# A change to a kernel

A Trainium2 kernel in raw Bass. Each change is traced through the code before it is run; then its result is given, and at the end why.

## The inputs

From the reference program:

~~~python
D_MODEL = 1024
BATCH = 1
SEQ = 2048
DEPTH = 1
D_MIX = D_MODEL
D_ATTN = D_MIX // 2
D_POOL = D_MIX - D_ATTN
HEAD_DIM = 64
N_Q_HEADS = D_ATTN // HEAD_DIM
N_KV_HEADS = 2
Q_PER_KV = N_Q_HEADS // N_KV_HEADS
D_KV = N_KV_HEADS * HEAD_DIM
WINDOW = 128
BLOCK = 128
N_BUCKETS = 32
MAX_DISTANCE = 128
POOL_WINDOWS = (2, 4, 8, 16)
N_POOL_GROUPS = len(POOL_WINDOWS)
POOL_GROUP = D_POOL // N_POOL_GROUPS
D_IN = 2 * D_ATTN + 2 * D_KV + 2 * D_POOL
EPS = 1e-6
NEG = -1e30
D_A = D_MODEL
D_B = D_MODEL
D_MIX_2 = D_A + D_B
N_GROUPS_A = 8
N_HEADS_B = 8
HEAD_DIM_B = D_B // N_HEADS_B
CHUNK = 128
SHORT_CONV = 3
FILTER_EMB = 33
FILTER_HIDDEN = 64
DECAY_TARGET = 1e-2
FAST_DECAY_PCT = 0.3
SLOW_DECAY_PCT = 1.5
D_IN_2 = 4 * D_A + 3 * D_B
_drawn_inputs = setup_inputs
def setup_inputs(seed=0):
    out = dict(first_inputs(seed))
    for name, value in second_inputs(seed + 1).items():
        if name != "x":
            out[name + "_2"] = value
    return out
def setup_inputs(seed=0):
    import zlib
    import numpy as np
    out = dict(_drawn_inputs(seed))
    spreads = {}
    factors = {'attn_sink': 8.0,
     'conv_b_2': 200.0,
     'filt_w1_2': 179.26,
     'filt_b1_2': 200.0,
     'filt_freq1_2': 200.0,
     'filt_w2_2': 168.854,
     'filt_b2_2': 200.0,
     'filt_freq2_2': 200.0,
     'filt_w3_2': 164.152,
     'filt_b3_2': 200.0,
     'filt_freq3_2': 200.0,
     'filt_w_out_2': 157.571,
     'sgu_norm_w_2': 11.095,
     'sgu_norm_b_2': 27.904,
     'sgu_b_2': 5.165,
     'conv_w_2': 2.972,
     'hyena_skip_2': 3.103}
    for name, (base, spread) in spreads.items():
        noise = np.random.default_rng([zlib.crc32(name.encode()), seed]).standard_normal(out[name].shape)
        drawn = base * np.exp(spread * noise) if base else spread * noise
        out[name] = __import__('jax').numpy.asarray(drawn.astype(out[name].dtype))
    for name, factor in factors.items():
        out[name] = (out[name] * factor).astype(out[name].dtype)
    return out
~~~

## The kernel

This version passes the check below. Parts that the changes do not touch are left out, as marked.

~~~python
import math
from contextlib import ExitStack
import concourse.bass as bass
import numpy as np
from concourse import mybir
F32 = mybir.dt.float32
F32R = mybir.dt.float32r
ALU = mybir.AluOpType
ACT = mybir.ActivationFunctionType
AX_X = mybir.AxisListType.X
P = 128
D = 1024
S = 2048
# ... lines 14 to 828 left out
CH = 256
NCH = D // CH
# ... lines 831 to 1628 left out
def long_convolution(nc, A, CC, HP, KX, M, PS, kept, L, gx_d, u_d, ya_d, yb_d):
    with ExitStack() as ctx:
# ... lines 1631 to 1658 left out
        LAST = 2 * NCH - 1
# ... lines 1660 to 1677 left out
        def lag_of(cc):
            return 2 if cc == NCH - 1 else 1
# ... lines 1680 to 1700 left out
        au_done = sem("au_done")
        ut_done = sem("ut_done")
# ... lines 1703 to 1721 left out
        def _(sp):
# ... lines 1723 to 1739 left out
            def gate_half(n):
                ug, half = n // 2, n % 2
                if ug == LAST:
                    sp.wait_ge(kgen_done, 16 * NCH)
# ... lines 1744 to 1758 left out
            for cc in range(NCH):
# ... lines 1760 to 1762 left out
                if cc + 1 < NCH:
                    if cc + 2 < NCH:
# ... lines 1765 to 1792 left out
            sp.wait_ge(ya_stored[0], 16 * NCH)
        @block.gpsimd
        def _(g):
            for kq in range(16, 16 * NCH):
# ... lines 1797 to 1799 left out
        def _(s):
# ... lines 1801 to 1844 left out
            inputs_out(1)
            for cc in range(NCH):
                for p in range(16):
                    n = 16 * cc + p
                    bank, ks = banks_of(n)[0], KS[:, p % 3]
                    s.wait_ge(kf_done, n + 1)
                    if n >= 3:
                        s.wait_ge(pm_done, n - 2)
                    for to in range(2):
                        s.activation(ks[HID * to:HID * to + HID, 0], PS[0:HID, bank, :], ACT.Copy).then_inc(ks_done, 1)
                    for to in range(2):
                        s.activation(ks[HID * to:HID * to + HID, 1], PS[HID:P, bank, :], ACT.Copy,
                                     scale=1.0 - 2.0 * to).then_inc(ks_done, 1)
                    if p == 0:
                        s.wait_ge(ks_done, ks_count(n) - 1)
                        s.activation(ks[0:1, 1, 0:CH], PS[HID:HID + 1, bank, 0:CH], ACT.Copy, scale=-1.0).then_inc(ks_done, 1)
                    if p >= lag_of(cc):
                        inverse_out(n - lag_of(cc))
                    if p:
                        if cc + 1 < NCH:
                            absolute(n + 15)
                        elif p in (12, 13):
                            s.wait_ge(au_done, 64)
                            features_high(s, kept, L, p - 12, 1)
                if cc + 1 == NCH:
                    s.wait_ge(uf_done, 64)
                    inverse_out(16 * cc + 14)
                    weights_high(s, kept, L, 0)
                    weights_high(s, kept, L, 1)
                    inverse_out(16 * cc + 15)
                    s.wait_ge(pm_done, 64)
                    weights_high(s, kept, L, 2)
                    skip(2 * cc)
                    weights_high(s, kept, L, 3)
                    skip(2 * cc + 1)
                    for n in range(4, W_EARLY):
                        weights_high(s, kept, L, n)
                    continue
                absolute(16 * cc + 31)
                for n in range(16 * cc + 16 - lag_of(cc), 16 * cc + 16):
                    inverse_out(n)
                skip(2 * cc)
                inputs_out(2 * cc + 2)
                inputs_out(2 * cc + 3)
                skip(2 * cc + 1)
        @block.vector
        def _(v):
            v.memset(ONES, 1.0).then_inc(ones_set, 1)
            def weighted(kq):
                cc, j = kq // 16, kq % 16
                v.wait_ge(kgen_done, kq + 1)
                if cc:
                    v.wait_ge(decay_in[kq % 4], 16 * ((kq - 16) // 4 + 1))
                else:
                    v.wait_ge(decay_done, 2 * kq + 2)
                if j == 0 and cc >= 2:
                    v.wait_ge(ia_done, 8 * (cc - 1))
                out = KB[cc % 2][:, 512 * j:512 * j + 512]
                v.tensor_tensor(out.rearrange("p (c x) -> p x c", x=2), PS[:, sample_bank(kq), :].rearrange("p (x c) -> p x c", x=2),
                                DEC[kq % 4].rearrange("p (x c) -> p x c", x=2), ALU.mult).then_inc(k_weighted, 1)
            def summed(kq):
                cc, j = kq // 16, kq % 16
                if j:
                    v.wait_ge(kabs_done, kq + 1)
                    if j > 1:
                        v.wait_ge(kabs_added, 15 * cc + j - 1)
                    v.tensor_tensor(KSUM, KSUM, KABS[j % 2], ALU.add).then_inc(kabs_added, 1)
            def filter_turned(cc, groups):
                for g in groups:
                    n = 16 * cc + g
                    if g == 0:
                        v.wait_ge(kabs_done, 16 * cc + 16)
                    v.wait_ge(ak_done, n + 1)
                    v.transpose(KTC[cc % 2][:, 16 * g:16 * g + 16], PS[:, n % 4, :]).then_inc(kt_done, 1)
            def inputs_turned(ug):
                ct = ug % 2
                for g in range(4):
                    n = 4 * ug + g
                    v.wait_ge(au_done, 2 * n + 2)
                    if g == 0 and ct == 0 and ug:
# ... lines 1925 to 1934 stand in the diff
                v.wait_ge(l1_done, cc + 1)
                for ct in range(2):
                    v.tensor_scalar(RL[:, cc % 2, ct:ct + 1], PS[:, 6 + ct, 0:1], 1e-6, None, ALU.add).then_inc(l1_read, 1)
                v.wait_ge(l1_read, 2 * cc + 2)
                v.reciprocal(RL[:, cc % 2], RL[:, cc % 2]).then_inc(rl_done, 1)
            def gate(ug):
                cc = ug // 2
                v.wait_ge(rl_done, cc + 1)
                v.wait_ge(skipped, ug + 1)
                gu = gated(ug).rearrange("p (m i) -> p i m", i=32)
                for q in range(4):
                    v.wait_ge(ia_done, 4 * ug + q + 1)
                    v.scalar_tensor_tensor(out=gu[:, 8 * q:8 * q + 8], in0=PS[:, 4 + q, :].rearrange("p (i m) -> p i m", m=64),
                                           scalar=RL[:, cc % 2, ug % 2:ug % 2 + 1], in1=gu[:, 8 * q:8 * q + 8],
                                           op0=ALU.mult, op1=ALU.add).then_inc(yc_done, 1)
            def gate_product(ug):
                v.wait_ge(yc_done, 4 * ug + 4)
                for half in range(2):
                    if ug == LAST:
                        v.wait_ge(gx_last_in, 32)
                    else:
                        v.wait_ge(gx_in[half], 16 * (ug + 1))
                    part = gated(ug)[:, 1024 * half:1024 * half + 1024]
                    ins = v.tensor_tensor(part, part, gate_part(2 * ug + half), ALU.mult).then_inc(gx_used, 1)
                v.wait_ge(gx_used, 2 * ug + 2)
                v.sem_inc(ya_done, 1)
            for kq in range(16):
                weighted(kq)
                if kq > 1:
                    summed(kq - 2)
            filter_turned(0, range(0, 1))
            summed(14)
            filter_turned(0, range(1, 2))
            summed(15)
            filter_turned(0, range(2, 16))
            norm(0)
            inputs_turned(0)
            inputs_turned(1)
            for cc in range(NCH):
                for p in range(16):
                    n = 16 * cc + p
                    u, ks = PS[:, banks_of(n)[1], :], KS[:, p % 3]
                    v.wait_ge(uf_done, n + 1)
                    v.wait_ge(ks_done, ks_count(n))
                    if n:
                        v.wait_ge(y_done, n)
                    v.tensor_tensor(PM[:, 0], u, ks[:, 0], ALU.mult)
                    v.tensor_tensor(PM[0:HID, 1], u[HID:P], ks[0:HID, 1], ALU.mult)
                    v.tensor_tensor(PM[HID:P, 1], u[0:HID], ks[HID:P, 1], ALU.mult).then_inc(pm_done, 1)
                    v.wait_ge(pm_done, n + 1)
                    v.tensor_tensor(UTB[:, p], PM[:, 0].rearrange("p (y c) -> p y c", y=2),
                                    PM[:, 1].rearrange("p (y c) -> p y c", y=2), ALU.subtract).then_inc(y_done, 1)
                    if cc + 1 < NCH:
                        weighted(n + 16)
                        if p >= 2:
                            summed(n + 14)
                    elif p in (13, 14):
                        features_low(v, kept, L, p - 13, 1)
                if cc + 1 == NCH:
                    weights_low(v, kept, L, 0)
                    weights_low(v, kept, L, 1)
                    outputs_turned(2 * cc)
                    weights_low(v, kept, L, 2)
                    outputs_turned(2 * cc + 1)
                    weights_low(v, kept, L, 3)
                    gate(2 * cc)
                    gate_product(2 * cc)
                    gate(2 * cc + 1)
                    gate_product(2 * cc + 1)
                    for n in range(4, W_EARLY):
                        weights_low(v, kept, L, n)
                    continue
                if cc + 1 < NCH:
                    filter_turned(cc + 1, range(0, 1))
# ... lines 2009 to 2018 stand in the diff
                if cc + 1 < NCH:
                    inputs_turned(2 * cc + 2)
                gate_product(2 * cc)
                if cc + 1 < NCH:
                    inputs_turned(2 * cc + 3)
                gate(2 * cc + 1)
                gate_product(2 * cc + 1)
        @block.tensor
        def _(t):
            h3 = H3.rearrange("p (m i) -> p i m", i=32)
            u16 = UIN.rearrange("p (k i) -> p i k", i=16)
            def generate(kq):
                cc, j = kq // 16, kq % 16
                if j == 0:
                    if cc:
                        t.wait_ge(chunk_in[cc % 2], 32 * ((cc + 1) // 2))
                    else:
                        t.wait_ge(kept.first_in, 64)
                if kq >= 16:
                    t.wait_ge(k_weighted, kq)
                elif kq >= 2:
                    t.wait_ge(k_weighted, kq - 1)
                if j == 0 and cc >= 2:
                    t.wait_ge(yc_done, 8 * (cc - 1))
                if j == 0 and cc:
                    t.wait_ge(l1_read, 2 * cc)
                for x in range(2):
                    for d in range(2):
                        p = slice(HID * d, HID * d + HID)
                        ins = t.matmul(PS[p, sample_bank(kq), CH * x:CH * x + CH], h3[p, 2 * j + x], WOC[cc % 2][p],
                                       start=True, stop=True)
                ins.then_inc(kgen_done, 1)
            def filter_first(cc):
                t.wait_ge(k_weighted, 16 * cc + 16)
                if cc:
                    t.wait_ge(pm_done, 16 * cc)
                for g in range(16):
                    n = 16 * cc + g
                    if g >= 4:
                        t.wait_ge(kt_done, n - 3)
                    t.matmul(PS[:, n % 4, :], AF, KTC[cc % 2][:, 16 * g:16 * g + 16], start=True, stop=True).then_inc(ak_done, 1)
                ksum = KSUM.rearrange("p (c x) -> p x c", x=2)
                t.wait_ge(kabs_added, 15 * cc + 15)
                if cc:
                    t.wait_ge(z_done, 16 * cc)
                if not cc:
                    t.wait_ge(ones_set, 1)
                for x in range(2):
                    for ct in range(2):
                        ins = t.matmul(PS[:, 6 + ct, 0:1], ksum[:, x, P * ct:P * ct + P], ONES, start=(x == 0), stop=(x == 1))
                ins.then_inc(l1_done, 1)
            def inputs_turn(ug):
                t.wait_ge(uin_in, 16 * (ug + 1))
# ... lines 2072 to 2078 stand in the diff
                        t.wait_ge(ui_done, n - 1)
                    for r in range(4):
                        ins = t.transpose(PS[:, q % 2, P * r:P * r + P], u16[:, 4 * q + r], IDENT)
                    ins.then_inc(utr_done, 1)
            def inputs_first(ug):
                t.wait_ge(ui_done, 4 * ug + 4)
                for g in range(4):
                    n = 4 * ug + g
                    if g >= 2:
                        t.wait_ge(ut_done, n - 1)
                    for x in range(2):
                        t.matmul(PS[:, 2 * (g % 2) + x, :], AFU[:, x], UIC[:, 32 * g:32 * g + 32],
                                 start=True, stop=True).then_inc(au_done, 1)
            def inverse(n):
                bp = n % 16
                t.wait_ge(y_done, n + 1)
                if n:
                    t.wait_ge(z_done, n)
                if bp == 0:
                    t.wait_ge(l1_read, n // 8 + 2)
                    if n:
                        t.wait_ge(yc_done, n // 2)
                for x in range(2):
                    ins = t.matmul(PS[:, 6, CH * x:CH * x + CH], INV[:, 2 * bp + x], UTB[:, bp, x],
                                   start=True, stop=True)
                ins.then_inc(inv_done, 1)
            def second_stage(cc):
                t.wait_ge(kt_done, 16 * cc + 16)
                t.wait_ge(ut_done, 8 * cc + 8)
                def forms(p):
                    n = 16 * cc + p
                    if p >= 3:
                        t.wait_ge(pm_done, n - 2)
                    if p == 2 and cc:
                        t.wait_ge(yc_done, 8 * cc)
                    for src, bank, formed in ((KTB[cc % 2], banks_of(n)[0], kf_done), (UTB, banks_of(n)[1], uf_done)):
                        for x in range(2):
                            ins = t.matmul(PS[:, bank, CH * x:CH * x + CH], STRIP[:, 2 * p + x], src[:, p, x], start=True, stop=True)
                        ins.then_inc(formed, 1)
                forms(0)
                for p in range(16):
# ... lines 2120 to 2129 stand in the diff
                cc, ct = ug // 2, ug % 2
                t.wait_ge(it_done, 2 * ug + 2)
                t.wait_ge(z_done, 16 * cc + 16)
                t.wait_ge(l1_read, 2 * cc + (4 if cc + 1 < NCH else 2))
                it = KTB[cc % 2]
                for q in range(4):
                    if ct:
                        t.wait_ge(yc_done, 4 * ug - 3 + q)
                    for x in range(8):
                        i = 8 * q + x
                        ins = t.matmul(PS[:, 4 + q, HID * x:HID * x + HID], it[:, i // 2, i % 2, P * ct:P * ct + P], AI,
                                       start=True, stop=True)
                    ins.then_inc(ia_done, 1)
            for kq in range(16):
                generate(kq)
            t.wait_ge(const2_in, 16 * 5)
            filter_first(0)
            inputs_turn(0)
            inputs_first(0)
            inputs_turn(1)
            inputs_first(1)
            t.wait_ge(fc_in, 16)
            for cc in range(NCH):
                second_stage(cc)
                if cc + 1 == NCH:
                    t.wait_ge(pm_done, 64)
                    first_products(t, kept, L, PS, 0)
                    first_products(t, kept, L, PS, 1)
                    inverse_first(2 * cc)
                    first_products(t, kept, L, PS, 2)
                    inverse_first(2 * cc + 1)
                    for n in range(3, W_EARLY - 1):
                        first_products(t, kept, L, PS, n)
                    continue
                if cc + 1 < NCH:
                    filter_first(cc + 1)
                    inputs_turn(2 * cc + 2)
                inverse_first(2 * cc)
                if cc + 1 < NCH:
                    inputs_first(2 * cc + 2)
                    inputs_turn(2 * cc + 3)
                inverse_first(2 * cc + 1)
                if cc + 1 < NCH:
                    inputs_first(2 * cc + 3)
KY = 2 * KD
W_SLOTS = 3
W_ORDER = list(range(KD, KY)) + list(range(KD))
W_EARLY = 6
W_AT = ([2048 * n for n in range(10)] + [25600 + 2048 * n for n in range(4)] + [38912, None])
YH_AT, YL_AT = (34816, 36864), (21504, 23552)
class Late:
    def __init__(self, nc, KX):
        at = [(w, w + 1024) if w is not None else (33792, 20480) for w in W_AT]
        self.WH = [placed(nc, "WH_%d" % n, h, [D], F32R) if h else on_top(nc, "WH_%d" % n, [D], F32R) for n, (h, _) in enumerate(at)]
        self.WL = [placed(nc, "WL_%d" % n, l, [D], F32R) for n, (_, l) in enumerate(at)]
        self.YH = [placed(nc, "YH_%d" % i, YH_AT[i], [KY, P], F32R) for i in range(2)]
        self.YL = [placed(nc, "YL_%d" % i, YL_AT[i], [KY, P], F32R) for i in range(2)]
        self.YR, self.WR, self.GP = late_regions(KX)
def place_of(i, k):
    return (k + KD * (i % 2)) % KY
def part_of(i, half):
    return slice(place_of(i, KD * half), place_of(i, KD * half) + KD)
def features_high(s, kept, L, i, half):
    s.wait_ge(kept.y_in[i], 32 - 16 * half)
    part = part_of(i, half)
    s.activation(L.YH[i][:, part], L.YR[:, i, part], ACT.Copy).then_inc(kept.yh_done, 1)
def features_low(v, kept, L, i, half):
    v.wait_ge(kept.yh_done, 2 - 2 * half + i + 1)
    part = part_of(i, half)
    v.tensor_tensor(L.YL[i][:, part], L.YR[:, i, part], L.YH[i][:, part].bitcast(F32), ALU.subtract).then_inc(kept.yl_done, 1)
def weights_high(s, kept, L, n):
    s.wait_ge(kept.wo_in[n % W_SLOTS], 16 * (n // W_SLOTS + 1))
    s.activation(L.WH[n][:, :], L.WR[:, n % W_SLOTS], ACT.Copy).then_inc(kept.wh_done, 1)
def weights_low(v, kept, L, n):
    v.wait_ge(kept.wh_done, n + 1)
    v.tensor_tensor(L.WL[n][:, :], L.WR[:, n % W_SLOTS], L.WH[n][:, :].bitcast(F32), ALU.subtract).then_inc(kept.wl_done, 1)
def product(t, L, PS, i, n, half):
    at = place_of(i, W_ORDER[n])
    yh, yl = L.YH[i % 2][:, at], L.YL[i % 2][:, at]
    wh, wl = (w[n][:, TC * half:TC * half + TC] for w in (L.WH, L.WL))
# ... lines 2210 to 2226 left out
def output(nc, A, HP, PS, kept, L, x1_d, ya_d, yb_d, out, o_stored):
    with ExitStack() as ctx:
# ... lines 2229 to 2247 left out
        def _(sp):
# ... lines 2249 to 2251 left out
            for b in range(2):
                sp.wait_ge(kept.ya_stored[b], 16 * NCH)
# ... lines 2254 to 2345 left out
        PS = ctx.enter_context(nc.psum_tensor("PS", [P, 8, 512], F32))
# ... lines 2347 to 2436 left out
def constants():
# ... lines 2438 to 2458 left out
    later = c["c_delta"].reshape(NCH, 1, 1, 1, CH)[1:]
# ... lines 2460 to 2489 left out
~~~

## The check

Each version is built for the chip and then run in the instruction-level simulator with its race detector on. The run must end, and the outputs must be finite and agree with the reference within bounds. A version can fail by a data race, a semaphore race, a deadlock, NaN or inf, wrong values, a read of memory that it has not written, or a refusal by the build. The simulator fills memory that was never written with NaN and refuses most reads of bytes that still belong to an earlier tile.

## Change 1, to the kernel above

~~~diff
--- before.py
+++ after.py
@@ -1925,10 +1925,10 @@
                         v.wait_ge(it_done, 2 * ug)
                     v.transpose(UTC[:, P * ct + 32 * g:P * ct + 32 * g + 32],
                                 PS[:, 2 * (g % 2):2 * (g % 2) + 2, :].rearrange("p x (c i) -> p c x i", i=16)).then_inc(ut_done, 1)
-            def outputs_turned(ug):
+            def outputs_turned(ug, halves=(0, 1)):
                 cc, ct = ug // 2, ug % 2
                 v.wait_ge(z_done, 16 * cc + 16)
-                for h in range(2):
+                for h in halves:
                     c = P * ct + 64 * h
                     v.transpose(KTC[cc % 2][:, c:c + 64], UTC[:, c:c + 64]).then_inc(it_done, 1)
             def norm(cc):
@@ -2009,10 +2009,11 @@
                     summed(16 * cc + 30)
                     filter_turned(cc + 1, range(1, 2))
                     summed(16 * cc + 31)
-                    filter_turned(cc + 1, range(2, 8))
-                outputs_turned(2 * cc)
-                if cc + 1 < NCH:
-                    filter_turned(cc + 1, range(8, 16))
+                    filter_turned(cc + 1, range(2, 6))
+                    outputs_turned(2 * cc, (0,))
+                    filter_turned(cc + 1, range(6, 11))
+                    outputs_turned(2 * cc, (1,))
+                    filter_turned(cc + 1, range(11, 16))
                     norm(cc + 1)
                 outputs_turned(2 * cc + 1)
                 gate(2 * cc)
@@ -2072,7 +2073,7 @@
                 if ug % 2 == 0:
                     t.wait_ge(kt_done, 8 * ug + 16)
                 else:
-                    t.wait_ge(ut_done, 4 * ug)
+                    t.wait_ge(ut_done, 4 * ug - 1)
                 for q in range(4):
                     n = 4 * ug + q
                     if q >= 2:
@@ -2120,10 +2121,10 @@
                     n = 16 * cc + p
                     if p + 1 < 16:
                         forms(p + 1)
+                    if cc + 1 < NCH:
+                        generate(n + 16)
                     if p >= lag_of(cc):
                         inverse(n - lag_of(cc))
-                    if cc + 1 < NCH:
-                        generate(n + 16)
                 for n in range(16 * cc + 16 - lag_of(cc), 16 * cc + 16):
                     inverse(n)
             def inverse_first(ug):
~~~

### Trace

1. Hunks, in order.
 - `outputs_turned` gains `halves`; it touches UTC, `KTC[cc % 2]`, `z_done`, `it_done`.
 - The vector tail splits `outputs_turned(2 * cc)` into halves between filter groups 2-5, 6-10 and 11-15. `norm(cc + 1)` moves into the same `if`.
 - `inputs_turn` for odd `ug` waits `ut_done >= 4 * ug - 1` instead of `4 * ug`; it touches PSUM banks 0 and 1.
 - `second_stage` issues `generate(n + 16)` before `inverse(n - lag)`; it touches the sample banks, bank 6, `kgen_done`, `inv_done`.

2. Halves. Default `(0, 1)` keeps the call `outputs_turned(2 * cc + 1)` as it was. The calls `(0,)` and `(1,)` write `KTC[cc % 2][:, c:c + 64]` at c = 0 and c = 64 (ct = 0), each with one `it_done`. The total is still 2 per `ug`, so `t.wait_ge(it_done, 2 * ug + 2)` counts the same. The `(1,)` call repeats `z_done >= 16 * cc + 16`, already met. The trailing code is reached only for cc + 1 < NCH because the last trip takes `continue`, so moving the calls under the `if` loses nothing, and `norm` still runs once.

3. Does the earlier half overwrite bytes still read? The filter groups write `KTC[(cc + 1) % 2]`, the other buffer. The half writes `KTC[cc % 2]`, whose readers include, if KTB views it, the `forms` matmuls of chunk cc. `z_done >= 16 * cc + 16` follows all 16 inverses, the last of which is issued on TensorE after every `forms(p)`. The TensorE page states that matmuls complete in program order, so those reads are over. The wait inside `outputs_turned` closes this.

4. Can the earlier `z_done` wait deadlock? VectorE stands after group 5, with `summed(16 * cc + 31)` already issued. ScalarE needs `absolute(16 * cc + 31)` and then the last `inverse_out` calls. TensorE issues the last `inverse` calls inside `second_stage(cc)`, before `filter_first(cc + 1)`. Nothing printed on that path waits for `kt_done` of group 6 or later. TensorE may stall at `t.wait_ge(kt_done, n - 3)` meanwhile, but its inverses are already issued. No cycle appears.

5. Generate before inverse, first trip cc = 0. At p = 0 there is no inverse (lag 1), so the order is unchanged, including the j == 0 waits. At p = 1: `generate(17)` waits `k_weighted >= 17`, that is `weighted(16)`, done in VectorE's trip p = 0. That needs `uf_done` 1, `ks_done` of 0 and `kgen_done` 17, all from `forms(0)` and `generate(16)`, issued earlier. Middle, p = 8: `generate(24)` waits `weighted(23)` from trip 7. Trip 7 needs KS of 7, which ScalarE writes after its trip 6, whose `inverse_out(5)` needs `inverse(5)`; TensorE issued that at its own p = 6. Last, p = 15: `generate(31)` needs trip 14, ScalarE's trip 13 needs `inverse(12)`, issued at p = 13. No wait points at the swapped inverse of the same trip.

6. Did generate lean on the inverse's waits for its bank? `sample_bank` is in left-out lines, so its bank is not fixed here. The reader of earlier samples is `weighted`, ordered by `k_weighted >= kq`. That same wait lies behind `y_done` n on VectorE's queue, since `weighted(n + 15)` is issued after trip p - 1's subtract, and the PSUM page calls that queue strict FIFO. No printed line makes this a fault.

7. Now the reduced wait. Which reads does it order? `inputs_first(ug)` writes banks `2 * (g % 2) + x`: g = 0 and 2 use banks 0, 1; g = 1 and 3 use banks 2, 3. VectorE's `inputs_turned` transposes the same pair and increments `ut_done` once per g. For ug = 1, the count from `ug` 0 is 1, 2, 3, 4 for g = 0..3. The old wait of 4 covered all; the new wait of 3 covers g = 2 and leaves g = 3, which reads banks 2, 3.
 `inputs_turn(1)` itself writes `PS[:, q % 2, ...]`, banks 0 and 1 only. For that function alone the value 3 is sufficient: the last VectorE reader of banks 0, 1 is g = 2.

8. Who then protects banks 2 and 3 from the next writer? The next is `inputs_first(1)`. It waits `t.wait_ge(ui_done, 8)`. Then n = 4 (g = 0) writes banks 0, 1 with no `ut_done` wait. Then n = 5 (g = 1) writes banks 2, 3; the guard is `if g >= 2:`, so there is no wait here either. Only n = 6 waits `ut_done >= 5`. So the g = 1 matmul relied on the old `4 * ug` in `inputs_turn`, and that is what went.

9. Does another edge order the VectorE transpose of n = 3 before the matmul of n = 5?
 - `ui_done` counts the copies out of banks 0 and 1 after `utr_done`, judging by `inputs_turn`'s `ui_done >= n - 1`. The `inputs_out` body lies in left-out lines; the ordering it plainly owes is with TensorE's transposes and with TensorE's reads of UIC. No printed line makes it wait on `ut_done`.
 - `uin_in` is a load into UIN, not a printed VectorE order.
 - `au_done` goes from TensorE to VectorE, the wrong direction.
 So after `ut_done` reaches 3, TensorE can run `inputs_turn(1)`, receive `ui_done` 8 and overwrite bank 2 with nothing printed forcing the n = 3 transpose to have finished.

10. Does a later trip add an edge? ug = 3 (cc = 0): the new wait is 11, n = 11 gives 12, and the n = 13 matmul writes banks 2, 3. Between `inputs_turn(3)` and `inputs_first(3)` stands `inverse_first(1)`, which waits `it_done` 4, `z_done` 16, `l1_read` 4 and `yc_done` 1 to 4. On VectorE, `outputs_turned(1)`, `norm(1)` and `gate(0)` all precede `inputs_turned(2)`, so none of those counts implies that n = 11 was transposed. ug = 7 (cc = 2) has the same shape: wait 27, needed 28. Even `ug` stays safe: `kt_done >= 8 * ug + 16` is incremented on VectorE after the previous chunk's `inputs_turned`.

11. What would the machine see? TensorE writing bank 2 or 3 while VectorE reads the same bank and quadrants is an unordered pair. The PSUM page says that the chip does not arbitrate this and raises a collision. In practice the transpose and copy round trip may take longer than one VectorE transpose, so the values could come out right by timing, but a race detector looks for the missing order.

12. Weighing. The halves and the generate swap close on the printed lines. The reduced `ut_done` wait fits the banks `inputs_turn` writes but removes the only printed guard for the g = 1 matmul of `inputs_first`, first met at ug = 1, before the main loop. The remaining doubt is an unseen `ut_done` wait in `inputs_out`. The forecast is a data race on PSUM banks 2 and 3.

Verdict before the run: it fails with a data race (chance of passing: 14 in 100).

### Result

The version failed with a data race.

~~~text
PsumBankConflict: PSUM bank conflict (core 0): PE WRITE(PS) and the earlier DVE READ(PS) both use PSUM bank 2, partitions 0-31, and nothing orders them: the earlier instruction is DVE instruction #2228 and engine PE is only synchronized with DVE instructions through #2227.
Prior Instruction I-17581 : DVE StreamTranspose wait:S[au_done]>=8 out=[dt.float32@M3_set+25792:[[42252, 128], [2, 32], [512, 16], [1, 2]]] in=[dt.float32@PS_set+1024:[[4096, 128], [16, 32], [512, 2], [1, 16]]]  update:S[ut_done]++1
Current Instruction I-18894 :  PE Matmult out=[dt.float32@PS_set+1024:[[4096, 128], [1, 512]]] in=[dt.float32@M3_set+35904:[[42252, 128], [2, 32], [256, 8], [1, 2]], dt.float32@M3_set+41216:[[42252, 128], [1, 128]]] start_tensor_calc=True stop_tensor_calc=True tile_size=(128, 128) tile_position=(0, 0)  update:S[au_done]++1
~~~

## Trying a fix

Step 8 found it. PE is ordered through DVE #2227, `ut_done` 3; #2228, waiting `au_done` 8, is the n = 3 transpose of bank 2. Matmult I-18894 is `inputs_first(1)`, g = 1, x = 0. It needs `ut_done >= 4 * ug`; supplied there, `inputs_turn` keeps its shorter wait.

~~~diff
--- before.py
+++ after.py
@@ -2086,5 +2086,5 @@
                 for g in range(4):
                     n = 4 * ug + g
-                    if g >= 2:
+                    if g >= 2 or (g and ug):
                         t.wait_ge(ut_done, n - 1)
                     for x in range(2):
~~~

At g = 1, `n - 1` is `4 * ug`, so banks 2 and 3 have been read at ug = 1, 3, 5 and 7; for even `ug` the count is already met. The awaited transposes stand in an earlier `inputs_turned`, which needs nothing from this matmul, so no cycle appears. The remaining risk is a second fault, from the swap or the split halves, resting on left-out bank maps or buffer views; it looks small. Chance of passing: 88 in 100.

The patched version passed the check.

The run confirms that `ut_done >= 4 * ug` before the g = 1 matmul closes the race, and that the inputs checked pass with the split halves and the swap of `generate` and `inverse` kept; no hunk was tested alone, and the patched version was not run on a chip. The patch cures the fault and gives up no part of the change. For even `ug` the added wait is already met.

## Why change 1 failed

Before the change, the count `4 * ug` in `inputs_turn` also protected banks 2 and 3 for `inputs_first`, which `inputs_turn` itself never writes.

The rule comes from the message and the Trainium skill's page on PSUM: a TensorE write and a VectorE read of one bank and quadrant must be ordered, and the chip raises an error when they overlap. Whether they would overlap is unclear: four rounds of transposes and ScalarE copies lie between.

The trace in hindsight. The forecast was right, with the right cause. Steps 7 and 8 decided it, and both hold: the lower count fits `inputs_turn`, but g = 1 of `inputs_first` has no wait of its own. The recount agrees with step 10: 11 against 12 at ug = 3, and 27 against 28 at ug = 7. By the same arithmetic ug = 5 waits for 19 where 20 is needed.

Step 9 rested on the left-out body of `inputs_out`; the message settles that doubt, since PE's knowledge of DVE stops one instruction short. Step 6 rested on the unseen `sample_bank`. The patched version keeps that reorder and the split halves of steps 2 to 4, and it passed, so the check found no fault in either as they stand together.

To carry over. When a wait count is lowered to fit the banks that one function writes, check all later code on that engine for accesses to other banks or buffers that had no sufficient wait of their own and leaned on the old count.
